# Second gate's copy moved into the MoE phase, with router logits and shared-expert PSUM banks and waits arranged around it

A Trainium2 kernel in raw Bass, reviewed for correctness before it was run.

## The reference

~~~python
import jax, jax.numpy as jnp
from jax import lax
import numpy as np
D_MODEL = 1024
BATCH = 1
SEQ = 256
DEPTH = 2
N_EVEN = (DEPTH + 1) // 2
N_ODD = DEPTH // 2
SB_HEADS = 8
SB_HEAD_DIM = 64
SB_WIDTH = SB_HEADS * SB_HEAD_DIM
Q_BLOCK = 128
CONV_WIDTH = D_MODEL // 2
CONV_KERNEL = 31
EVEN_IN = 3 * SB_WIDTH + 2 * CONV_WIDTH
EVEN_MIX = SB_WIDTH + CONV_WIDTH
POOL_WINDOWS = (2, 4, 8, 16)
POOL_GROUP = D_MODEL // len(POOL_WINDOWS)
N_EXPERTS = 64
TOP_K = 8
N_GROUPS = 8
TOPK_GROUPS = 4
EXPERT_FF = 256
SHARED_FF = 256
ROUTED_SCALE = 2.5
MOE_BLOCK = 256
EPS = 1e-6
kernel_name = "hybrid_sb_conformer_pool_moe_adaln"
def rmsnorm(x, g):
    xf = x.astype(jnp.float32)
    y = xf * lax.rsqrt(jnp.mean(xf * xf, axis=-1, keepdims=True) + EPS)
    return (y * g.astype(jnp.float32)).astype(x.dtype)
def layernorm(x, g, b):
    xf = x.astype(jnp.float32)
    mu = jnp.mean(xf, axis=-1, keepdims=True)
    var = jnp.mean(jnp.square(xf - mu), axis=-1, keepdims=True)
    y = (xf - mu) * lax.rsqrt(var + EPS)
    return (y * g.astype(jnp.float32) + b.astype(jnp.float32)).astype(x.dtype)
def modulate(h, shift, scale):
    return h * (1 + scale) + shift
def stick_breaking_attention(q, k, v):
    S = q.shape[1]
    scale = SB_HEAD_DIM ** -0.5
    outs = []
    for i in range(S // Q_BLOCK):
        t0, t1 = i * Q_BLOCK, (i + 1) * Q_BLOCK
        qb, kb, vb = q[:, t0:t1], k[:, :t1], v[:, :t1]
        z = jnp.einsum('bqhd,bkhd->bhqk', qb, kb).astype(jnp.float32) * scale
        causal = jnp.arange(t1)[None, :] < jnp.arange(t0, t1)[:, None]
        log_beta = jax.nn.log_sigmoid(z)
        log_1m = jnp.where(causal, jax.nn.log_sigmoid(-z), 0.0)
        log_rem = lax.cumsum(log_1m, axis=3, reverse=True) - log_1m
        a = jnp.where(causal, jnp.exp(log_beta + log_rem), 0.0)
        outs.append(jnp.einsum('bhqk,bkhd->bqhd', a.astype(vb.dtype), vb))
    return jnp.concatenate(outs, axis=1)
def causal_depthwise_conv(u, w, b):
    y = lax.conv_general_dilated(u, w, window_strides=(1,), padding=[(CONV_KERNEL - 1, 0)],
                                 dimension_numbers=('NWC', 'WIO', 'NWC'),
                                 feature_group_count=u.shape[-1])
    return y + b
def even_mixer(h, w_in, dw_w, dw_b, ln_g, ln_b, w_out):
    B, S, _ = h.shape
    proj = h @ w_in
    q = proj[..., 0:SB_WIDTH].reshape(B, S, SB_HEADS, SB_HEAD_DIM)
    k = proj[..., SB_WIDTH:2 * SB_WIDTH].reshape(B, S, SB_HEADS, SB_HEAD_DIM)
    v = proj[..., 2 * SB_WIDTH:3 * SB_WIDTH].reshape(B, S, SB_HEADS, SB_HEAD_DIM)
    a_val = proj[..., 3 * SB_WIDTH:3 * SB_WIDTH + CONV_WIDTH]
    a_gate = proj[..., 3 * SB_WIDTH + CONV_WIDTH:]
    att = stick_breaking_attention(q, k, v).reshape(B, S, SB_WIDTH)
    u = a_val * jax.nn.sigmoid(a_gate)
    u = causal_depthwise_conv(u, dw_w, dw_b)
    u = jax.nn.silu(layernorm(u, ln_g, ln_b))
    return jnp.concatenate([att, u], axis=-1) @ w_out
def trailing_mean(u, w):
    S = u.shape[1]
    cs = jnp.cumsum(u.astype(jnp.float32), axis=1)
    prev = jnp.pad(cs, ((0, 0), (w, 0), (0, 0)))[:, :S]
    cnt = jnp.minimum(jnp.arange(1, S + 1), w).astype(jnp.float32)[None, :, None]
    return ((cs - prev) / cnt).astype(u.dtype)
def odd_mixer(h, w_in, w_grp, ch_scale, w_out):
    u = h @ w_in
    outs = []
    for gi, w in enumerate(POOL_WINDOWS):
        ug = u[..., gi * POOL_GROUP:(gi + 1) * POOL_GROUP]
        pooled = trailing_mean(ug, w) - ug
        outs.append(jnp.einsum('bsc,cd->bsd', pooled, w_grp[gi]))
    y = jnp.concatenate(outs, axis=-1) * ch_scale
    return y @ w_out
def route(xf, w_router, bias):
    N = xf.shape[0]
    per_group = N_EXPERTS // N_GROUPS
    scores = jax.nn.sigmoid(xf.astype(jnp.float32) @ w_router.astype(jnp.float32))
    biased = scores + bias.astype(jnp.float32)
    grp_score = lax.top_k(biased.reshape(N, N_GROUPS, per_group), 2)[0].sum(-1)
    _, gidx = lax.top_k(grp_score, TOPK_GROUPS)
    gmask = jax.nn.one_hot(gidx, N_GROUPS, dtype=jnp.float32).sum(axis=1) > 0
    emask = jnp.repeat(gmask, per_group, axis=1)
    _, idx = lax.top_k(jnp.where(emask, biased, -jnp.inf), TOP_K)
    wts = jnp.take_along_axis(scores, idx, axis=1)
    wts = wts / jnp.sum(wts, axis=-1, keepdims=True) * ROUTED_SCALE
    return idx, wts
def routed_experts(xf, idx, wts, w1, w3, w2):
    N, D = xf.shape
    M = N * TOP_K
    flat_e = idx.reshape(-1)
    flat_tok = jnp.arange(M, dtype=jnp.int32) // TOP_K
    flat_w = wts.reshape(-1)
    order = jnp.argsort(flat_e)
    e_s, tok_s, w_s = flat_e[order], flat_tok[order], flat_w[order]
    counts = jnp.bincount(flat_e, length=N_EXPERTS)
    padded = (counts + MOE_BLOCK - 1) // MOE_BLOCK * MOE_BLOCK
    pend = jnp.cumsum(padded)
    pstart = pend - padded
    gstart = jnp.cumsum(counts) - counts
    dest = pstart[e_s] + (jnp.arange(M) - gstart[e_s])
    n_blocks = (M + MOE_BLOCK - 1) // MOE_BLOCK + N_EXPERTS
    P = n_blocks * MOE_BLOCK
    slot_tok = jnp.full((P,), N, dtype=jnp.int32).at[dest].set(tok_s)
    slot_w = jnp.zeros((P,), jnp.float32).at[dest].set(w_s)
    block_e = jnp.clip(jnp.searchsorted(pend, jnp.arange(n_blocks) * MOE_BLOCK, side='right'),
                       0, N_EXPERTS - 1)
    xpad = jnp.concatenate([xf, jnp.zeros((1, D), xf.dtype)], axis=0)
    def body(acc, blk):
        tok_b, w_b, e = blk
        xb = xpad[tok_b]
        hb = jax.nn.silu(xb @ w1[e]) * (xb @ w3[e])
        yb = (hb @ w2[e]).astype(jnp.float32) * w_b[:, None]
        return acc.at[tok_b].add(yb), None
    acc, _ = lax.scan(body, jnp.zeros((N + 1, D), jnp.float32),
                      (slot_tok.reshape(n_blocks, MOE_BLOCK), slot_w.reshape(n_blocks, MOE_BLOCK), block_e))
    return acc[:N]
def moe_ffn(h, w_router, bias, w1, w3, w2, s1, s3, s2):
    B, S, D = h.shape
    xf = h.reshape(B * S, D)
    idx, wts = route(xf, w_router, bias)
    routed = routed_experts(xf, idx, wts, w1, w3, w2)
    shared = (jax.nn.silu(xf @ s1) * (xf @ s3)) @ s2
    return (shared.astype(jnp.float32) + routed).astype(h.dtype).reshape(B, S, D)
def setup_inputs(seed: int = 0) -> dict:
    key = jax.random.key(seed)
    ks = jax.random.split(key, 26)
    f32 = jnp.float32
    D = D_MODEL
    nrm = lambda k, shape, fan: jax.random.normal(k, shape, f32) * (fan ** -0.5)
    rnd = lambda k, shape, s: s * jax.random.normal(k, shape, f32)
    return {
        "x": jax.random.normal(ks[0], (BATCH, SEQ, D), f32),
        "c": jax.random.normal(ks[1], (BATCH, D), f32),
        "ada_w": rnd(ks[2], (DEPTH, D, 6 * D), 0.01),
        "ada_b": rnd(ks[3], (DEPTH, 6 * D), 0.02),
        "norm1_g": 1.0 + rnd(ks[4], (DEPTH, D), 0.05),
        "norm2_g": 1.0 + rnd(ks[5], (DEPTH, D), 0.05),
        "ev_w_in": nrm(ks[6], (N_EVEN, D, EVEN_IN), D),
        "ev_dw_w": nrm(ks[7], (N_EVEN, CONV_KERNEL, 1, CONV_WIDTH), CONV_KERNEL),
        "ev_dw_b": rnd(ks[8], (N_EVEN, CONV_WIDTH), 0.02),
        "ev_ln_g": 1.0 + rnd(ks[9], (N_EVEN, CONV_WIDTH), 0.05),
        "ev_ln_b": rnd(ks[10], (N_EVEN, CONV_WIDTH), 0.02),
        "ev_w_out": nrm(ks[11], (N_EVEN, EVEN_MIX, D), EVEN_MIX),
        "od_w_in": nrm(ks[12], (N_ODD, D, D), D),
        "od_w_grp": nrm(ks[13], (N_ODD, len(POOL_WINDOWS), POOL_GROUP, POOL_GROUP), POOL_GROUP),
        "od_scale": 1.0 + rnd(ks[14], (N_ODD, D), 0.1),
        "od_w_out": nrm(ks[15], (N_ODD, D, D), D),
        "moe_w_router": nrm(ks[16], (DEPTH, D, N_EXPERTS), D),
        "moe_bias": rnd(ks[17], (DEPTH, N_EXPERTS), 0.01),
        "moe_w1": nrm(ks[18], (DEPTH, N_EXPERTS, D, EXPERT_FF), D),
        "moe_w3": nrm(ks[19], (DEPTH, N_EXPERTS, D, EXPERT_FF), D),
        "moe_w2": nrm(ks[20], (DEPTH, N_EXPERTS, EXPERT_FF, D), EXPERT_FF),
        "sh_w1": nrm(ks[21], (DEPTH, D, SHARED_FF), D),
        "sh_w3": nrm(ks[22], (DEPTH, D, SHARED_FF), D),
        "sh_w2": nrm(ks[23], (DEPTH, SHARED_FF, D), SHARED_FF),
        "final_g": 1.0 + rnd(ks[24], (D,), 0.05),
    }
def reference(x, c, ada_w, ada_b, norm1_g, norm2_g, ev_w_in, ev_dw_w, ev_dw_b, ev_ln_g, ev_ln_b,
              ev_w_out, od_w_in, od_w_grp, od_scale, od_w_out, moe_w_router, moe_bias, moe_w1,
              moe_w3, moe_w2, sh_w1, sh_w3, sh_w2, final_g):
    cond = jax.nn.silu(c)
    for l in range(DEPTH):
        mod = cond @ ada_w[l] + ada_b[l]
        sh1, sc1, g1, sh2, sc2, g2 = [m[:, None, :] for m in jnp.split(mod, 6, axis=-1)]
        h = modulate(rmsnorm(x, norm1_g[l]), sh1, sc1)
        i = l // 2
        if l % 2 == 0:
            y = even_mixer(h, ev_w_in[i], ev_dw_w[i], ev_dw_b[i], ev_ln_g[i], ev_ln_b[i], ev_w_out[i])
        else:
            y = odd_mixer(h, od_w_in[i], od_w_grp[i], od_scale[i], od_w_out[i])
        x = x + g1 * y
        h = modulate(rmsnorm(x, norm2_g[l]), sh2, sc2)
        x = x + g2 * moe_ffn(h, moe_w_router[l], moe_bias[l], moe_w1[l], moe_w3[l], moe_w2[l],
                             sh_w1[l], sh_w3[l], sh_w2[l])
    return rmsnorm(x, final_g)
_drawn_inputs = setup_inputs
def setup_inputs(seed=0):
    import zlib
    import numpy as np
    out = dict(_drawn_inputs(seed))
    spreads = {}
    factors = {'norm1_g': 2.785, 'ev_dw_b': 5.718, 'ev_ln_g': 4.267, 'ev_ln_b': 19.397}
    for name, (base, spread) in spreads.items():
        noise = np.random.default_rng([zlib.crc32(name.encode()), seed]).standard_normal(out[name].shape)
        drawn = base * np.exp(spread * noise) if base else spread * noise
        out[name] = __import__('jax').numpy.asarray(drawn.astype(out[name].dtype))
    for name, factor in factors.items():
        out[name] = (out[name] * factor).astype(out[name].dtype)
    return out
~~~

## The kernel before

This version deadlocked:

~~~text
DeadlockException: Deadlock detected!
simulate(): machine quiescent with 33 timeline(s) still parked — deadlock:
  core 0 I-1545: parked on SemWait { wait: SyncWait { sync_type: semaphore, id: 129, ant_name: Some("rms_ready"), wait_mode: sem_ge_imm, wait_value: Some(3), wait_reg: None }, receive_overhead_ns: 7 }
  core 0 I-1547: parked on DeviceAcquire { device: Engine { engine: DVE, component: WAIT_STAGE }, role: OTHER, parts: DeviceParts { mask: 65535, mode: 0 } }
  core 0 I-1549: parked on DeviceAcquire { device: Engine { engine: DVE, component: WAIT_STAGE }, role: OTHER, parts: DeviceParts { mask: 65535, mode: 0 } }
  core 0 I-161: parked on SemWait { wait: SyncWait { sync_type: semaphore, id: 142, ant_name: Some("shared_used"), wait_mode: sem_ge_imm, wait_value: Some(1), wait_reg: None }, receive_overhead_ns: 0 }
  core 0 I-3504: parked on DeviceAcquire { device: Engine { engine: PE, component: WAIT_STAGE }, role: OTHER, parts: DeviceParts { mask: 65535, mode: 0 } }
  core 0 I-3504: parked on SemWait { wait: SyncWait { sync_type: semaphore, id: 130, ant_name: Some("xn_ready"), wait_mode: sem_ge_imm, wait_value: Some(3), wait_reg: None }, receive_overhead_ns: 29 }
  core 0 I-3505: parked on DeviceAcquire { device: Engine { engine: PE, component: WAIT_STAGE }, role: OTHER, parts: DeviceParts { mask: 65535, mode: 0 } }
  core 0 I-3506: parked on DeviceAcquire { device: Engine { engine: PE, component: WAIT_STAGE }, role: OTHER, parts: DeviceParts { mask: 65535, mode: 0 } }
[cut]
~~~

Parts that the change does not touch are left out, as marked.

~~~python
from contextlib import ExitStack
import concourse.bass as bass
from concourse import mybir
F32 = mybir.dt.float32
F32R = mybir.dt.float32r
I32 = mybir.dt.int32
ALU = mybir.AluOpType
ACT = mybir.ActivationFunctionType
AX_X = mybir.AxisListType.X
P = 128
D = 1024
T = 256
TC = T // P
KD = D // P
HEADS, DH = 8, 64
SBW = HEADS * DH
CW = D // 2
TAPS = 31
PADC = TAPS - 1
MC = CW // P
WINDOWS = (2, 4, 8, 16)
PADP = 16
E = 64
GROUPS, PER = 8, 8
TOPG = 4
FF = 256
ROUTED_SCALE = 2.5
EPS = 1e-6
BIG = 1e30
BLK = 64
NBLK = T // BLK
PAIRS = E // 2
ADA = 6 * D
UNIT = 2048
NSLOT = 12
ROW = 512
SIDE = 3
HB = 256
TW = P + 4
LOG0 = 23
LIST = 64
GW = 2 * P
# ... lines 43 to 52 left out
def trunk(nc, x_d, vec_d, ada_w, ada_b, ev_w_in, ev_w_out, od_w_in, od_w_grp, od_w_out,
          w_router, moe_bias, w1, w3, w2, s1, s3, s2, final_g, out_d):
    with ExitStack() as ctx:
        def sb(name, shape, dt=F32, where=ctx):
            return where.enter_context(nc.sbuf_tensor(name, shape, dt))
        def sem(name):
            return ctx.enter_context(nc.semaphore(name))
        PS = ctx.enter_context(nc.psum_tensor("PS", [P, 8, 512], F32))
        ring = sb("ring", [P, NSLOT + SIDE, UNIT])
        x = sb("x", [P, TC, D])
        xn = sb("xn", [P, TC, D])
        hT = sb("hT", [P, KD, T])
        gates = sb("gates", [P, 2, D])
        vec = sb("vec", [P, V_N])
# ... lines 67 to 73 left out
        shf = sb("shf", [P, 2, KD])
        wr = sb("wr", [P, KD, E])
        biasr = sb("biasr", [P, 2, E])
        ident = sb("ident", [P, P])
# ... lines 78 to 117 left out
        shs = xg1[:].rearrange("p k s -> p (k s)")[:, 0:512]
        shid = hT[:].rearrange("p k t -> p (k t)")[:, 0:2 * T].rearrange("p (m t) -> p m t", m=2)
        sc = sb("sc", [P, TC, E])
        bz = sb("bz", [P, TC, E])
        bz2 = sb("bz2", [P, TC, E])
# ... lines 123 to 162 left out
        gate_filled = sem("gate_filled")
        gate_ready = sem("gate_ready")
        final_landed = sem("final_landed")
        router_landed = sem("router_landed")
# ... lines 167 to 228 left out
        ADA_ORDER = [(l, g, k) for l, g in ((0, 0), (0, 1), (1, 0), (0, 2), (1, 1), (1, 2)) for k in range(KD)]
        ADA_BANK = {(0, 0): 4, (0, 1): 4, (1, 0): 7, (0, 2): 4, (1, 1): 4, (1, 2): 4}
        PARAM_ORDER = [(0, 0), (1, 0), (0, 1), (1, 1)]
        PARAM_BANK = {(0, 0): 7, (1, 0): 4, (0, 1): 7, (1, 1): 7}
        SECTION_COL = {"gate": 3 * SBW + CW, "val": 3 * SBW, "k": SBW, "q": 0, "v": 2 * SBW, "low": 0, "high": 512}
        IN_DONE = {"gate": 7, "val": 8, "k": 14, "q": 16, "v": 18, "low": 22, "high": 26}
# ... lines 235 to 303 left out
        PIECES = [("gate", 0), ("val", 0), ("gate", 1), ("val", 1), ("gate", 2), ("val", 2), ("gate", 3), ("val", 3),
                  ("k", 0), ("k", 1), ("q", 0), ("q", 1), ("k", 2), ("k", 3), ("q", 2), ("q", 3), ("v", 0), ("v", 1)]
        NEVEN = len(PIECES)
        NACT_EVEN = 14
        BANKS = (0, 1, 2, 3, 5, 6, 0, 1, 2, 3, 5, 6, 2, 3, 2, 3, 2, 3)
# ... lines 309 to 312 left out
        def _(sp):
# ... lines 314 to 320 left out
            PAIR_ORDER = ((0, 0), (0, 1), (1, 0), (1, 1), (0, 2), (1, 2))
# ... lines 322 to 345 left out
            for l in range(2):
# ... lines 347 to 350 left out
                if l == 0:
                    load(ahead)
                    sp.wait_ge(logits_filled, 1)
                    sp.dma_start(wr[:].rearrange("p k e -> p (k e)"),
                                 w_router[1].rearrange("(p k) e -> p (k e)", k=KD)).then_inc(router_landed, 16)
                else:
# ... lines 357 to 417 left out
        def _(act):
            SMALL = 4
            act.dma_start(vec[:], vec_d).then_inc(small_landed, 16)
            act.dma_start(wr[:].rearrange("p k e -> p (k e)"),
                          w_router[0].rearrange("(p k) e -> p (k e)", k=KD)).then_inc(small_landed, 16)
            for l in range(2):
# ... lines 424 to 436 left out
                    act.wait_ge(x_landed, 16)
                for c in range(TC):
                    if n:
                        act.wait_ge(x_added, TC * (n - 1) + c + 1)
                    own.step(nc.scalar.activation(xn[:, c, :], x[:, c, :], ACT.Square, scale=float(D) ** -0.5,
                                                  accum_out=stat[:, c:c + 1]))
                    own.wait()
                    nc.scalar.activation(stat[:, 2 + c:3 + c], stat[:, c:c + 1], ACT.Sqrt, bias=eps[:, 0:1]
                                         ).then_inc(rms_ready, 1)
            def modulate(n, ks=range(KD)):
                act.wait_ge(params_ready, (1, 3, 2, 4)[n])
                for k in ks:
                    act.wait_ge(xT_filled, KD * n + 2 * (k // 2) + 2)
                    nc.scalar.activation(hT[:, k, :], PS[:, k // 2, (k % 2) * HB:(k % 2) * HB + HB], ACT.Identity,
                                         scale=scl[:, n % 2, k:k + 1], bias=shf[:, n % 2, k:k + 1]
                                         ).then_inc(hT_ready, 1)
            def copy_gate(l, g):
                act.wait_ge(gate_filled, 2 * l + g + 1)
                nc.scalar.copy(gates[:, g, :].rearrange("p (b n) -> p b n", b=2), PS[:, 5:7, :]
                               ).then_inc(gate_ready, 1)
            act.wait_ge(eps_ready, 1)
            square_sums(0)
            modulate(0, range(4))
            def take(*numbers):
                for i in numbers:
                    kind, m = PIECES[i]
                    act.wait_ge(proj_filled, i + 1)
                    if kind == "gate":
                        ins = nc.scalar.activation(sig[:, m, :], piece_bank(i), ACT.Sigmoid)
                    elif kind == "v":
                        ins = nc.scalar.copy(v[:, m, :], piece_bank(i))
                    elif kind == "k":
                        ins = nc.scalar.copy(kT[:, m, :], piece_bank(i))
                    else:
                        ins = nc.scalar.mul(qT[:, m, :], piece_bank(i), DH ** -0.5)
                    ins.then_inc(proj_taken, 1)
            def scores(*heads):
                for h in heads:
                    b, hh = h // 4, h % 4
                    act.wait_ge(z_filled, h + 1)
                    own.step(nc.scalar.activation(lg[:, b, hh, :], PS[:, 5 + h % 2, 0:384], ACT.Abs))
                    nc.scalar.copy(zs[:, b, hh, :], PS[:, 5 + h % 2, 0:384]).then_inc(z_taken, 1)
            def softplus(b):
                own.wait()
                own.step(nc.scalar.activation(lg[:, b], lg[:, b], ACT.Exp, scale=-1.0))
                own.wait()
                nc.scalar.activation(lg[:, b], lg[:, b], ACT.Ln, bias=1.0).then_inc(softplus_ready, 1)
            def exponentials(b):
                act.wait_ge(suffix_taken, 4 * b + 4)
                nc.scalar.activation(zs[:, b], zs[:, b], ACT.Exp).then_inc(exp_ready, 1)
            def attended(b):
                for j in range(2 * b, 2 * b + 2):
                    act.wait_ge(att_filled, j + 1)
                    nc.scalar.copy(mixT[:, j, :], PS[:, 7, 0:T]).then_inc(att_taken, 1)
            take(0, 2, 4, 6, 8, 9, 10, 11)
            scores(0, 1)
            take(12)
            scores(2, 3)
            softplus(0)
            take(13, 14, 15)
            scores(4, 5)
            exponentials(0)
            take(16)
            scores(6, 7)
            softplus(1)
            take(17)
            attended(0)
            act.wait_ge(centred, 1)
            nc.scalar.activation(cv, sig[:], ACT.Square).then_inc(squared, 1)
            exponentials(1)
            act.wait_ge(ln_filled, 2)
            nc.scalar.activation(PS[:, 3, HB:2 * HB], PS[:, 3, 0:T], ACT.Sqrt, bias=eps[:, 0:1]).then_inc(ln_root, 1)
            copy_gate(0, 0)
            attended(1)
            act.wait_ge(ln_ready, 1)
            for m in range(MC):
                nc.scalar.activation(mixT[:, 4 + m, :], sig[:, m, :], ACT.Silu, scale=vec[:, V_LG + m:V_LG + m + 1],
                                     bias=vec[:, V_LB + m:V_LB + m + 1]).then_inc(conv_mix, 1)
            def gather_out(f, filled, gp, part):
                act.wait_ge(f.gather_filled, filled)
                for k in range(2 * part, 2 * part + 2):
                    ins = nc.scalar.activation(xg[gp][:, k, :], PS[:, 7, (k % 2) * GW:(k % 2 + 1) * GW],
                                               ACT.Identity, scale=scl[:, 1, k:k + 1], bias=shf[:, 1, k:k + 1])
                ins.then_inc(f.gather_taken, 1)
            def more_gather_out(f, filled, j):
                act.wait_ge(f.gather_filled, filled)
                for k in range(4 * j, 4 * j + 4):
                    ins = nc.scalar.activation(xg[0][:, k, 0:P], PS[:, 7, (k % 4) * P:(k % 4 + 1) * P],
                                               ACT.Identity, scale=scl[:, 1, k:k + 1], bias=shf[:, 1, k:k + 1])
                ins.then_inc(f.gather_taken, 1)
            def silu(f, pr):
                act.wait_ge(f.up_filled, pr + (f.base + 1))
                nc.scalar.activation(hid[:], PS[:, 6, 0:FF], ACT.Silu).then_inc(f.silu_ready, 1)
            def turn_out(f, pr):
                act.wait_ge(f.turn_filled, pr + (f.base + 1))
                nc.scalar.copy(hotT[:], PS[:, 7, :].rearrange("p (c n) -> p c n", c=TC)[:, :, 0:TW]
                               ).then_inc(f.turn_taken, 1)
            def y_high(f, pr):
                act.wait_ge(f.down_filled, pr + (f.base + 1))
                act.wait_ge(f.slotw_ready, pr + (f.base + 1))
                nc.scalar.activation(yh[:].rearrange("p (b n) -> p b n", b=2), PS[:, 4:6, :], ACT.Copy,
                                     scale=wslot[:, 0:1]).then_inc(f.y_high, 1)
            def moe(l):
                square_sums(2 * l + 1)
                modulate(2 * l + 1)
                act.wait_ge(logits_filled, l + 1)
                nc.scalar.activation(sc[:], PS[:, 6, 0:TC * E].rearrange("p (c e) -> p c e", c=TC), ACT.Sigmoid
                                     ).then_inc(scores_ready, 1)
                act.wait_ge(shared_filled, l + 1)
                nc.scalar.activation(shs, PS[:, 4, :], ACT.Silu).then_inc(shared_silu, 1)
                f = main[l]
                for part in range(4):
                    gather_out(f, part + 1, 0, part)
                def pair(pr, n, to_come=4):
                    silu(f, pr)
                    for h in range(2):
                        if to_come > 2:
                            gather_out(f, pr * 2 + (5 + h), 1 - n // 2, 2 * (n % 2) + h)
                        elif to_come == 1:
                            more_gather_out(f, 2 * PAIRS + 1 + h, h)
                    turn_out(f, pr)
                    y_high(f, pr)
                with act.Fori(0, PAIRS // 4 - 1) as it:
                    for n in range(4):
                        pair(it * 4 + n, n)
                for n in range(4):
                    pair(PAIRS - 4 + n, n, 4 - n)
                act.wait_ge(ctl_ready, l + 1)
                trips = act.value_load(ctl[0:1, 0:1], min_val=1, max_val=LIST // 4)
                with act.Fori(0, trips) as i:
                    silu(f, i + PAIRS)
                    turn_out(f, i + PAIRS)
                    y_high(f, i + PAIRS)
                    for j in range(2):
                        more_gather_out(f, i * 2 + (2 * PAIRS + 3 + j), j)
            copy_gate(0, 1)
            moe(0)
            square_sums(2)
            modulate(2, range(4))
            for i in range(KD):
                act.wait_ge(proj_filled, NEVEN + i + 1)
                if i == 0:
                    act.wait_ge(pool_consts, 1)
                nc.scalar.copy(up[:, i, PADP:], piece_bank(NEVEN + i)).then_inc(proj_taken, 1)
            for i in range(KD):
                act.wait_ge(grp_filled, i + 1)
                nc.scalar.activation(mixT[:, i, :], piece_bank(NEVEN + i), ACT.Copy, scale=vec[:, V_OS + i:V_OS + i + 1]
                                     ).then_inc(grp_taken, 1)
            copy_gate(1, 0)
            copy_gate(1, 1)
            moe(1)
            square_sums(4)
            for c in range(TC):
                act.wait_ge(out_ready, c + 1)
                act.dma_start(out_d[c * P:(c + 1) * P, :], x[:, c, :]).then_inc(stored, 16)
        @block.vector
        def _(dve):
            own = Chain(dve, dve_step)
            V = nc.vector
            def scale_x(n, cs=range(TC)):
                for c in cs:
                    dve.wait_ge(rms_ready, TC * n + c + 1)
                    own.step(V.reciprocal(stat[:, c:c + 1], stat[:, 2 + c:3 + c]))
                    own.wait()
                    if n < 4:
                        V.tensor_scalar(xn[:, c, :], x[:, c, :], stat[:, c:c + 1], None, ALU.mult
                                        ).then_inc(xn_ready, 1)
                    else:
                        V.scalar_tensor_tensor(out=x[:, c, :], in0=x[:, c, :], scalar=stat[:, c:c + 1],
                                               in1=gates[:, 0, :], op0=ALU.mult, op1=ALU.mult).then_inc(out_ready, 1)
            def modulate(n, ks):
                dve.wait_ge(params_ready, (1, 3, 2, 4)[n])
                for k in ks:
                    dve.wait_ge(xT_filled, KD * n + 2 * (k // 2) + 2)
                    V.tensor_scalar(hT[:, k, :], PS[:, k // 2, (k % 2) * HB:(k % 2) * HB + HB], scl[:, n % 2, k:k + 1],
                                    shf[:, n % 2, k:k + 1], ALU.mult, ALU.add).then_inc(hT_ready, 1)
            def split_x(l):
                for c in range(TC):
                    src = x[:, c, :].rearrange("p (q k) -> p k q", k=KD)
                    own.step(V.tensor_scalar(xh[:, c, :, :], src, stat[:, c:c + 1], None, ALU.mult))
                    own.wait()
                    ins = V.scalar_tensor_tensor(out=xl[:, c, :, :], in0=src, scalar=stat[:, c:c + 1],
                                                 in1=xh[:, c, :, :].bitcast(F32), op0=ALU.mult, op1=ALU.subtract)
                ins.then_inc(split_ready, 1)
            def take_row(l, g):
                n = ADA_ORDER.index((l, g, 0))
                dve.wait_ge(ada_used, n + KD)
                row = PS[:, ADA_BANK[l, g], :]
                if g != 1 and n:
                    dve.wait_ge(cols_filled, {(1, 0): 1, (0, 2): 2, (1, 2): 3}[l, g])
                if g == 1:
                    dve.wait_ge(bias_landed, 16 * 4)
                    if l == 1:
                        dve.wait_ge(gate_filled, 2)
                    ins = V.tensor_tensor(gate_row[:], row, gate_bias[:, l, :], ALU.add)
                else:
                    ins = V.tensor_copy(rows[:], row)
                ins.then_inc(row_taken, 1)
            def params(l, which):
                dve.wait_ge(cols_filled, PARAM_ORDER.index((l, which)) + 1)
                cols = PS[:, PARAM_BANK[l, which], :].rearrange("p (i r) -> p r i", i=4)
                halves = lambda t: t.rearrange("p (a i) -> p a i", a=2)
                bias = V_AB + (2 * l + which) * 2 * KD
                gain = (V_G1 if which == 0 else V_G2) + l * KD
                own.step(V.tensor_tensor(halves(shf[:, which, :]), cols[:, 0:64:32], halves(vec[:, bias:bias + KD]),
                                         ALU.add))
                own.step(V.tensor_tensor(halves(scl[:, which, :]), cols[:, 64:128:32],
                                         halves(vec[:, bias + KD:bias + 2 * KD]), ALU.add))
                own.wait()
                V.scalar_tensor_tensor(out=scl[:, which, :], in0=scl[:, which, :], scalar=1.0,
                                       in1=vec[:, gain:gain + KD], op0=ALU.add, op1=ALU.mult).then_inc(params_ready, 1)
            def residual(l, which):
                dve.wait_ge(gate_ready, 2 * l + which + 1)
                for c in range(TC):
                    if which == 0:
                        dve.wait_ge(out_filled, 4 * l + 2 * c + 2)
                    own.step(V.tensor_tensor(xn[:, c, :].rearrange("p (b n) -> p b n", b=2), PS[:, 2 * c:2 * c + 2, :],
                                             gates[:, which, :].rearrange("p (b n) -> p b n", b=2), ALU.mult))
                    own.wait()
                    V.tensor_tensor(x[:, c, :], x[:, c, :], xn[:, c, :], ALU.add).then_inc(x_added, 1)
            def route(l):
                split_x(l)
                if l == 0:
                    dve.wait_ge(consts, 1)
                for par in range(2):
                    for c in range(TC):
                        own.step(V.tensor_copy(idw[:, par, c, 0:P], ident[:]))
                dve.wait_ge(scores_ready, l + 1)
                own.step(V.tensor_tensor(bz[:], sc[:], biasr[:, l:l + 1, :].to_broadcast([P, TC, E]), ALU.add))
                own.wait()
                for c in range(TC):
                    for g in range(GROUPS):
                        ins = V.max(top[:, c * GROUPS + g, :], bz[:, c, g * PER:(g + 1) * PER])
                own.step(ins)
                own.wait()
                own.step(V.tensor_tensor(gsc[:], top[:, :, 0], top[:, :, 1], ALU.add))
                own.wait()
                for c in range(TC):
                    cs = slice(c * GROUPS, (c + 1) * GROUPS)
                    other = gsc[:, cs].unsqueeze(1).to_broadcast([P, GROUPS, GROUPS])
                    self_ = gsc[:, cs].unsqueeze(2).to_broadcast([P, GROUPS, GROUPS])
                    own.step(V.tensor_tensor(gcmp[:, cs, :], other, self_, ALU.is_gt))
                    own.step(V.tensor_tensor(geq[:, cs, :], other, self_, ALU.is_equal))
                    own.wait()
                    own.step(V.tensor_tensor(geq[:, cs, :], geq[:, cs, :], lower[:], ALU.mult))
                own.wait()
                own.step(V.tensor_tensor(gcmp[:], gcmp[:], geq[:], ALU.add))
                own.wait()
                own.step(V.tensor_reduce(grank[:], gcmp[:], AX_X, ALU.add))
                own.wait()
                own.step(V.tensor_scalar(grank[:], grank[:], TOPG - 0.5, None, ALU.is_lt))
                own.wait()
                own.step(V.tensor_scalar(goff[:], grank[:], BIG, -BIG, ALU.mult, ALU.add))
                own.wait()
                by_group = [P, TC * GROUPS, PER]
# ... lines 692 to 703 left out
                dve.wait_ge(sel_ready, l + 1)
                own.step(V.tensor_tensor(wts[:], sel[:], sc[:], ALU.mult))
                own.wait()
                own.step(V.tensor_reduce(wsum[:], wts[:], AX_X, ALU.add))
# ... lines 708 to 936 left out
        def _(pe):
            M = nc.tensor.matmul
# ... lines 939 to 975 left out
            def piece(i, parts, sub, kind="col"):
                n = 8 // len(parts)
                for hk, unit in enumerate(parts):
                    s = landed_wait(unit)
                    wv = slot_view(s, n)
                    for kk in range(n):
                        k = hk * n + kk
                        if kind == "v":
                            ins = M(piece_bank(i), hT[:, k, sub * P:(sub + 1) * P], wv[:, kk, :],
                                    start=(k == 0), stop=(k == KD - 1))
                        else:
                            ins = M(piece_bank(i), wv[:, kk, sub * P:(sub + 1) * P], hT[:, k, :],
                                    start=(k == 0), stop=(k == KD - 1))
                return ins
# ... lines 990 to 995 left out
                    s = landed_wait(("out", l, i))
                    wv = slot_view(s, 2)
                    order = [(r, c, h) for r in range(2) for c in range(TC) for h in range(2)]
                    if i == 3:
                        order.sort(key=lambda o: o[1])
                    for r, c, h in order:
                        kk = 2 * i + r
                        if c == 0 and h == 0:
                            ready(kk)
                        ins = M(PS[:, 2 * c + h, :], mixT[:, kk, c * P:(c + 1) * P],
                                wv[:, r, h * 512:(h + 1) * 512], start=(kk == 0), stop=(kk == KD - 1))
                        if kk == KD - 1:
                            ins.then_inc(out_filled, 1)
                    if i < 3:
                        ins.then_inc(out_used, 1)
            def gather(f, gp, part):
                for k in range(2 * part, 2 * part + 2):
                    o, n = (k % 2) * GW, 0
                    for c in range(TC):
                        for half in (xh, xl):
                            ins = M(PS[:, 7, o:o + GW], half[:, c, k, :], hot[:, gp, c, :],
                                    start=(n == 0), stop=(n == 3))
                            n += 1
                ins.then_inc(f.gather_filled, 1)
            def up(f, gp, first_slot, experts, freed=()):
                for slots in experts:
                    for _, sm, val in slots[0:2]:
                        pe.wait_ge(sm, val)
                for k in range(KD):
                    for hf, slots in enumerate(experts):
                        rows = slice(hf * BLK, (hf + 1) * BLK)
                        tokens = slice(first_slot + hf * BLK, first_slot + (hf + 1) * BLK)
                        s = slots[0][0]
                        w13 = ring[:, s:s + 2, :].rearrange("p j (k n) -> p j k n", k=KD)
                        ins = M(PS[rows, 6, :], xg[gp][:, k, tokens], w13[:, :, k, :], start=(k == 0), stop=(k == KD - 1))
                        if k == 0 and hf < len(freed):
                            ins.then_inc(freed[hf], 1)
                ins.then_inc(f.up_filled, 1)
            def turn_hidden(f, hidden_at):
                pe.wait_ge(f.hidden_ready, hidden_at)
                for m in range(2):
                    ins = nc.tensor.transpose(PS[:, 6, m * P:(m + 1) * P], hid[:, m::2], ident[:])
                ins.then_inc(f.hidT_filled, 1)
            def turn(f, n, gather_at, freed=None):
                pe.wait_ge(f.gather_taken, gather_at)
                o = (n % 2) * P
                for c in range(TC):
                    ins = M(PS[:, 7, c * HB:c * HB + TW], hot[:, n // 2, c, o:o + P], idw[:, n % 2, c, :],
                            start=True, stop=True)
                    if freed is not None and c == 0:
                        ins.then_inc(freed, 1)
                ins.then_inc(f.turn_filled, 1)
            def down(f, experts, hidden_at):
                pe.wait_ge(f.hidT_taken, hidden_at)
                for slots in experts:
                    pe.wait_ge(slots[2][1], slots[2][2])
                for h in range(2):
                    for j in range(2):
                        for hf, slots in enumerate(experts):
                            rows = slice(hf * BLK, (hf + 1) * BLK)
                            ins = M(PS[rows, 4 + h, :], hidT[:, j, rows],
                                    slot_view(slots[2][0], 2)[:, j, h * 512:(h + 1) * 512],
                                    start=(j == 0), stop=(j == 1))
                ins.then_inc(f.down_filled, 1)
            def scatter(f, split_at):
                pe.wait_ge(f.y_split, split_at)
                for c in range(TC):
                    for h in range(2):
                        for part in (yh, yl):
                            ins = M(PS[:, 2 * c + h, :], hotT[:, c, 0:P], part[:, h * 512:(h + 1) * 512],
                                    start=False, stop=False, skip_group_check=True)
                ins.then_inc(f.scattered, 1)
            def more_gather(f, j, freed=None):
                for k in range(4 * j, 4 * j + 4):
                    o, n = (k % 4) * P, 0
                    for c in range(TC):
                        for part in (xh, xl):
                            ins = M(PS[:, 7, o:o + P], part[:, c, k, :], hot[:, 0, c, 0:P],
                                    start=(n == 0), stop=(n == 3))
                            if freed is not None:
                                ins.then_inc(freed, 1)
                                freed = None
                            n += 1
                ins.then_inc(f.gather_filled, 1)
            def moe(l):
                n = 2 * l + 1
                if l == 0:
                    pe.wait_ge(params_ready, 2)
                else:
                    pe.wait_ge(row_taken, 5)
                ada_units(l, 2)
                transposes(n, range(1))
                if l == 0:
                    pe.wait_ge(att_taken, 4)
                param_columns(l, 1)
                transposes(n, range(1, TC))
                pe.wait_ge(gate_ready, 2 * l + 1)
                gate_rows(l, 1)
                pe.wait_ge(hT_ready, KD * (n + 1))
                if l == 0:
                    pe.wait_ge(small_landed, 16 * 4)
                else:
                    pe.wait_ge(router_landed, 16)
                for c in range(TC):
                    for k in range(KD):
                        ins = M(PS[:, 6, c * E:(c + 1) * E], hT[:, k, c * P:(c + 1) * P], wr[:, k, :],
                                start=(k == 0), stop=(k == KD - 1))
                ins.then_inc(logits_filled, 1)
                for j in range(2):
                    s = landed_wait(("shared", l, j))
                    wv = slot_view(s, KD)
                    for m in range(2):
                        for k in range(KD):
                            ins = M(PS[:, 4 + j, m * HB:(m + 1) * HB], wv[:, k, m::2], hT[:, k, :],
                                    start=(k == 0), stop=(k == KD - 1))
                    if j == 0:
                        ins.then_inc(shared_used, 1)
                ins.then_inc(shared_filled, 1)
                pe.wait_ge(sel_ready, l + 1)
                pe.wait_ge(scores_ready, l + 1)
                for c in range(TC):
                    o = PS[:, 6, HB + c * E:HB + (c + 1) * E]
                    if c:
                        M(o, ones[:], sel[:, 0, :], start=True, stop=False)
                    M(o, before[:], sel[:, c, :], start=(c == 0), stop=True)
                for c in range(TC):
                    ins = M(PS[0:E, 6, HB + P:HB + P + 1], sel[:, c, :], ones[:, 0:1],
                            start=(c == 0), stop=(c == TC - 1))
                ins.then_inc(pos_filled, 1)
                f = main[l]
                B = f.base
                pe.wait_ge(f.hot_ready, 2)
                pe.wait_ge(split_ready, l + 1)
                gather(f, 0, 0)
                pe.wait_ge(shared_hidden, l + 1)
                s = landed_wait(("shared", l, 2))
                wv = slot_view(s, 2)
                for b in range(4):
                    c, h = b // 2, b % 2
                    for j in range(2):
                        ins = M(PS[:, b, :], shid[:, j, c * P:(c + 1) * P],
                                wv[:, j, h * 512:(h + 1) * 512], start=(j == 0), stop=(j == 1))
                    if b == 3:
                        ins.then_inc(shared_used, 1)
                    else:
                        pe.wait_ge(f.gather_taken, b + 1)
                        gather(f, 0, b + 1)
                pe.wait_ge(need_ready, l + 1)
                M(PS[0:E, 4, 0:3], before[0:E, 0:E], need[0:E, 0:3], start=True, stop=False)
                M(PS[0:E, 4, 0:3], ones[0:E, 0:E], need[0:E, 3:6], start=False, stop=True).then_inc(rank_filled, 1)
                pe.wait_ge(pick_ready, l + 1)
                for t in range(2):
                    for b in range(3):
                        ins = M(PS[0:1, 4, 8 + t * LIST:8 + (t + 1) * LIST], idcol[0:E, 1 - t, b:b + 1], pick[0:E, b, :],
                                start=(b == 0), stop=(b == 2))
                ins.then_inc(list_filled, 1)
                def pair(pr, n, gathers=True, first=False, last=False):
                    par, gp = n % 2, n // 2
                    def slot(hf, i):
                        s = 6 * par + 3 * hf + i
                        return s, landed[s], (pr - par) * 8 + (16 * expert_uses[l][s] + 16)
                    experts = [[slot(hf, i) for i in range(3)] for hf in range(2)]
                    if par == 0:
                        pe.wait_ge(f.gather_taken, pr * 2 + 4)
                    up(f, gp, par * P, experts, (more_up_free[l], more_down_free[l]) if last else ())
                    if not first:
                        pe.wait_ge(f.turn_taken, pr)
                    if gathers:
                        if par == 0:
                            pe.wait_ge(f.hot_ready, pr + 4)
                        gather(f, 1 - gp, 2 * par)
                    if last:
                        pe.wait_ge(f.hot_ready, PAIRS + 3)
                        more_gather(f, 0)
                    if not first:
                        scatter(f, pr)
                    turn_hidden(f, pr + 1)
                    if gathers:
                        pe.wait_ge(f.gather_taken, pr * 2 + 5)
                        gather(f, 1 - gp, 2 * par + 1)
                    if last:
                        pe.wait_ge(f.gather_taken, 2 * PAIRS + 1)
                        more_gather(f, 1)
                    if first:
                        pe.wait_ge(ctl_ready, l + 1)
                    down(f, experts, pr + 1)
                    if not gathers:
                        pe.wait_ge(f.hot_ready, pr + 3)
                    turn(f, n, 2 * PAIRS + 2 if last else pr * 2 + 6 if gathers else 2 * PAIRS)
                for n in range(4):
                    pair(n, n, first=n == 0)
                with pe.Fori(1, PAIRS // 4 - 1) as it:
                    for n in range(4):
                        pair(it * 4 + n, n)
                for n in range(4):
                    pair(PAIRS - 4 + n, n, gathers=n < 2, last=n == 3)
                trips = pe.value_load(ctl[0:1, 0:1], min_val=1, max_val=LIST // 4)
                with pe.Fori(0, trips) as i:
                    experts = [[(3 * hf + n, more_landed[l][3 * hf + n], i * 16 + 16) for n in range(3)]
                               for hf in range(2)]
                    pe.wait_ge(f.gather_taken, i * 2 + (2 * PAIRS + 2))
                    up(f, 0, 0, experts)
                    scatter(f, i + PAIRS)
                    turn(f, 0, i * 2 + (2 * PAIRS + 2), more_up_free[l])
                    turn_hidden(f, i + (PAIRS + 1))
                    down(f, experts, i + (PAIRS + 1))
                    pe.wait_ge(f.hot_ready, i + (PAIRS + 4))
                    pe.wait_ge(f.turn_taken, i + (PAIRS + 1))
                    more_gather(f, 0, more_down_free[l])
                    pe.wait_ge(f.gather_taken, i * 2 + (2 * PAIRS + 3))
                    more_gather(f, 1)
                scatter(f, trips + PAIRS)
                pe.wait_ge(f.gather_taken, trips * 2 + (2 * PAIRS + 2))
            pe.wait_ge(cond_ready, 1)
            ada_units(0, 0, range(3))
# ... lines 1211 to 1326 left out
_NAMES = ["x", "vec", "ada_w", "ada_b", "ev_w_in", "ev_w_out", "od_w_in", "od_w_grp", "od_w_out",
          "moe_w_router", "moe_bias", "moe_w1", "moe_w3", "moe_w2", "sh_w1", "sh_w3", "sh_w2", "final_g"]
def kernel(**inputs):
# ... lines 1330 to 1347 left out
    for name in _NAMES:
        arrays[f"in_{name}"] = np.ascontiguousarray(a[name])
        args.append(nc.dram_tensor(f"in_{name}", a[name].shape, mybir.dt.from_np(a[name].dtype),
                                   kind="ExternalInput").ap())
    args.append(nc.dram_tensor("out", (T, D), F32, kind="ExternalOutput").ap())
# ... lines 1353 to 1356 left out
~~~

## The change

The change places the ScalarE copy of each layer's second adaLN gate inside `moe(l)`, after the second norm's modulation. TensorE produces that gate in the same phase, so both engines meet it in the same order. The gate rows occupy PSUM banks 5 and 6 until copied, so the router logits move to bank 7, which is free by then. The shared expert's second up-projection, which writes bank 5, first waits for the copy.

~~~diff
--- before.py
+++ after.py
@@ -538,10 +538,11 @@
                                      scale=wslot[:, 0:1]).then_inc(f.y_high, 1)
             def moe(l):
                 square_sums(2 * l + 1)
                 modulate(2 * l + 1)
+                copy_gate(l, 1)
                 act.wait_ge(logits_filled, l + 1)
-                nc.scalar.activation(sc[:], PS[:, 6, 0:TC * E].rearrange("p (c e) -> p c e", c=TC), ACT.Sigmoid
+                nc.scalar.activation(sc[:], PS[:, 7, 0:TC * E].rearrange("p (c e) -> p c e", c=TC), ACT.Sigmoid
                                      ).then_inc(scores_ready, 1)
                 act.wait_ge(shared_filled, l + 1)
                 nc.scalar.activation(shs, PS[:, 4, :], ACT.Silu).then_inc(shared_silu, 1)
                 f = main[l]
@@ -568,9 +569,8 @@
                     turn_out(f, i + PAIRS)
                     y_high(f, i + PAIRS)
                     for j in range(2):
                         more_gather_out(f, i * 2 + (2 * PAIRS + 3 + j), j)
-            copy_gate(0, 1)
             moe(0)
             square_sums(2)
             modulate(2, range(4))
             for i in range(KD):
@@ -582,9 +582,8 @@
                 act.wait_ge(grp_filled, i + 1)
                 nc.scalar.activation(mixT[:, i, :], piece_bank(NEVEN + i), ACT.Copy, scale=vec[:, V_OS + i:V_OS + i + 1]
                                      ).then_inc(grp_taken, 1)
             copy_gate(1, 0)
-            copy_gate(1, 1)
             moe(1)
             square_sums(4)
             for c in range(TC):
                 act.wait_ge(out_ready, c + 1)
@@ -1097,12 +1096,14 @@
                 else:
                     pe.wait_ge(router_landed, 16)
                 for c in range(TC):
                     for k in range(KD):
-                        ins = M(PS[:, 6, c * E:(c + 1) * E], hT[:, k, c * P:(c + 1) * P], wr[:, k, :],
+                        ins = M(PS[:, 7, c * E:(c + 1) * E], hT[:, k, c * P:(c + 1) * P], wr[:, k, :],
                                 start=(k == 0), stop=(k == KD - 1))
                 ins.then_inc(logits_filled, 1)
                 for j in range(2):
+                    if j:
+                        pe.wait_ge(gate_ready, 2 * l + 2)
                     s = landed_wait(("shared", l, j))
                     wv = slot_view(s, KD)
                     for m in range(2):
                         for k in range(KD):
~~~

## The check

The check is the build for the chip, then a run in the instruction-level simulator with its race detector on. The run must end, and the outputs must be finite and agree with the reference within bounds. The ways it can end:

A. it passes
B. a data race: two accesses to the same memory (SBUF, PSUM or DRAM) that nothing orders, a PSUM bank conflict among them
C. a semaphore race: a wait that different increments can meet, or an increment or clear that is not ordered with a wait and can change what the wait sees
D. deadlock or hang: instructions wait on each other for ever, whether the build finds the cycle, the simulator stops, or the run times out
E. NaN or inf turns up in an output or on the way
F. wrong values: finite, but they differ from the reference by more than the check allows
G. a read of memory that was never written or still holds another tile's data, or an access out of bounds
H. the build refuses the kernel: no space, an operand or instruction that the hardware rules do not allow, or a check of the builder such as low-precision accumulation
I. the chip stops the program with an error

## The review, before the run

**The old cycle.** ScalarE ran `copy_gate(0, 1)` before `moe(0)`, so it waited for `gate_filled` 2. TensorE raises that in `gate_rows(l, 1)`, after `transposes(n, ...)`, which needs `xn_ready` 3. That needs `rms_ready` 3, from `square_sums(1)`, which stood behind the blocked copy. This matches the parked waits on `rms_ready` 3 and `xn_ready` 3.

**New order, layer 0.**
- ScalarE runs `square_sums(1)`, `modulate(1)`, `copy_gate(0, 1)`, then waits for `logits_filled`.
- TensorE runs the transposes and parameter columns, `pe.wait_ge(gate_ready, 1)`, `gate_rows(0, 1)`, then waits for `hT_ready` 16.
- `gate_ready` 1 comes from `copy_gate(0, 0)`, long before. `gate_rows` needs nothing from `modulate(1)`.
- The added `pe.wait_ge(gate_ready, 2 * l + 2)` needs only `gate_rows` and ScalarE's finished modulation. No cycle remains here.

**Layer 1.** The same order holds with `gate_ready` 3 before `gate_rows` and 4 before the second shared projection. Copies run (0,0), (0,1), (1,0), (1,1) on one engine, so counts 1 to 4 are unambiguous. `residual` waits for `2 * l + which + 1`, which matches.

**Banks 5 and 6.** `copy_gate` reads `PS[:, 5:7, :]`, meaning banks 5 and 6 only. While it may be running, TensorE writes logits in bank 7 and the shared `j == 0` result in bank 4. The `j == 1` result in bank 5 sits behind the new wait. Position matmuls in bank 6 at `HB` follow that wait in program order. Leaving the logits in bank 6 would have overwritten the gate.

**Bank 7 before the logits.** The preceding use is `param_columns(l, 1)`, read by VectorE in `params`, since `PARAM_BANK` gives 7 for (0,1) and (1,1). `modulate` waits for `params_ready` 3 or 4 before raising `hT_ready`. TensorE waits for `KD * (n + 1)` before the logits, so the read is ordered by a chain of two semaphores. Attention's bank-7 reads are covered by `att_taken` 4. The (1,0) ada row is covered by `params_ready` 2.

**Bank 7 after the logits.** `gather(f, 0, 0)` overwrites it. `pe.wait_ge(scores_ready, l + 1)` already stands before the position matmuls, so the sigmoid's read is finished. The sigmoid reads the same 128 columns that the matmuls write.

**Accumulation flags.** The two logits groups run one after the other with `c` outermost. The PSUM page of the Trainium skill says a starting matmul clears written-bits over the bank but leaves the data. The finished first group therefore survives.

**SBUF reuse.**
- `gates[:, 1, :]` is rewritten in layer 1 after ScalarE has waited for `x_added` 4, which follows `residual(0, 1)`'s read.
- `gate_row` is protected by `dve.wait_ge(gate_filled, 2)` before the layer-1 row is stored.
- `wr` is reloaded only after `logits_filled` 1.

**`hT_ready` counts.** Norm 0 gives 4 on ScalarE and presumably 4 on VectorE. Norm 1 gives 8 on ScalarE. That makes 16, as waited.

**SyncE.** It was parked on `shared_used` 1. That fires at the end of `j == 0`, before the new wait, so this wait is not held by the copy.

**Numerics and shapes.** Only the PSUM bank of the logits changes. No arithmetic, dtype or extent differs.

**Least trusted.** The earlier run stopped at the start of `moe(0)`, so nothing after it was exercised with this gate order. The bodies of `gate_rows`, `param_columns` and the VectorE sequence are not shown. A hidden read of bank 6, or a missing order around banks 5 to 7 in the odd layer, would appear as a race or a second deadlock. No visible line supports either.

Chances: A 0.74, B 0.09, C 0.02, D 0.08, E 0.01, F 0.04, G 0.01, H 0.01, I 0.00.

Forecast: A

## The result

The version passed the check. It also gave the right result on a Trainium2 chip.

## Why

**The earlier stop.** In the version before, ScalarE ran `copy_gate(0, 1)` and then `moe(0)`, whose first step is `square_sums(1)`. The copy starts with `act.wait_ge(gate_filled, 2 * l + g + 1)`, here 2. TensorE reaches `gate_rows(l, 1)` only after both `transposes(n, ...)` calls in its own `moe(0)`.

The tool shows a TensorE wait parked on `xn_ready` 3 and I-1545 on `rms_ready` 3. `square_sums(1)` raises `rms_ready` 3, and it stood behind the copy. The list is cut before any ScalarE line, so the copy as the blocked ScalarE step is read from code order. By the same code order, `copy_gate(1, 1)` before `moe(1)` would have closed the same cycle in layer 1 (not run).

**Why the new order ends.** `copy_gate(l, 1)` now follows `square_sums(2 * l + 1)` and `modulate(2 * l + 1)`. The visible waits before TensorE's gate rows need nothing later on ScalarE: `gate_ready` is 1 or 3 there, raised by the first gate's copy. TensorE's new wait, `gate_ready` at `2 * l + 2`, stands after `gate_rows` and after `logits_filled`, and the copy needs neither `logits_filled` nor `shared_filled`. Had the copy been put after `act.wait_ge(shared_filled, l + 1)`, the two engines would have waited for each other (not run): TensorE's new wait stands before the matmul that raises `shared_filled`.

**Why the banks had to move.** In the old order the copy stood before `modulate`, so TensorE's wait on `hT_ready` at `KD * (n + 1)` also implied that the copy was done. In the new order the copy comes after, and `hT_ready` says nothing of it. TensorE may then run its next matmuls while ScalarE still reads `PS[:, 5:7, :]`.

- The logits go to `PS[:, 7, c * E:(c + 1) * E]`. Left in bank 6, they could have met the copy in the same bank and overwritten 128 columns of the gate (not run).
- The shared projection with `j == 0` writes bank 4, so it needs no wait for the copy.
- With `j == 1` it writes bank 5. The new wait is the only visible order against the copy. Without it, nothing visible but timing would separate them (not run).
- The position matmuls in bank 6 follow that wait, and also `pe.wait_ge(scores_ready, l + 1)`, which the sigmoid raises after the copy in ScalarE order.

**Why bank 7 is free.** `params` reads it before raising `params_ready`. `modulate` waits for that count before raising the `hT_ready` that the logits need. In layer 0, `pe.wait_ge(att_taken, 4)` covers attention's reads. Between the layers, TensorE ends `moe` with `pe.wait_ge(f.gather_taken, trips * 2 + (2 * PAIRS + 2))`. That is the full count: 4 opening reads, 60 from 30 pairs and 2 from the last pair make 66, and each extra trip adds 2. The first gather follows the `scores_ready` wait, so the sigmoid has finished.

**Reuse of the gate buffer.** `square_sums(2)` waits for `x_added` 4, after `residual(0, 1)` has read `gates[:, 1, :]`. The layer-1 copy stands later on ScalarE.

**What is not settled.** The earlier version stopped in the simulator; the new one passed there and gave the right result on a chip. No run tried the bank move or the new wait alone, so it is not shown that each was needed. The bodies of `gate_rows`, `param_columns` and `transposes`, and `piece_bank`, which picks the odd layer's banks, are left out above.

## On a chip

The PSUM page of the Trainium skill says that two engines in one bank and quadrant at once raise an error on the chip rather than stall, so the order around banks 5 to 7 must hold under real timing; in the code it rests on semaphores, above all the new `gate_ready` wait. The version also gave the right result on a Trainium2 chip, but nothing shown tells how many runs or timings that covers.

## The review in hindsight

The forecast was right. The deciding step was the trace of the new order: "The added `pe.wait_ge(gate_ready, 2 * l + 2)` needs only `gate_rows` and ScalarE's finished modulation." Together with the account of banks 5 and 6, it closed both the old cycle and the race that breaking it could have opened.

One link is missing. The review says that logits left in bank 6 "would have overwritten the gate", but not why the earlier order did not have that problem. There the copy stood before `modulate`, so the `hT_ready` wait covered it; moving the copy removed that cover. The sentence is also too firm: the two accesses would have been unordered, and the outcome would have hung on timing.

The check of bank 7 between layers was thin as well. The review did not cite the closing `gather_taken` wait of TensorE's `moe`, whose count shows that the first layer's reads are finished.

## What to carry to other kernels

When a step is moved later on one engine to break a deadlock, list the semaphores raised between its old place and its new one, which implied it was done; after the move they no longer do. For each PSUM bank the moved step touches, find the later accesses by other engines and see what orders each; where nothing does, give that access an explicit wait or another bank, and check that bank's own earlier and later users in the same way. Then place each new wait in code order against the increment that ends it, so that the repair does not close a second cycle.
